# A change to a kernel

A Trainium2 kernel in Tile for eight cores. Each change is traced through the code before it is run; then its result is given, and at the end why.

## The inputs

From the reference program:

~~~python
D_MODEL = 2048
BATCH = 1
SEQ = 256
DEPTH = 1
MIX_WIDTH = D_MODEL
CONV_WIDTH = MIX_WIDTH // 2
CONV_GROUPS = 8
CONV_K = 3
ATTN_WIDTH = MIX_WIDTH - CONV_WIDTH
N_DIFF_HEADS = 8
DIFF_DK = ATTN_WIDTH // N_DIFF_HEADS // 2
DIFF_DV = 2 * DIFF_DK
FFN_DIM = 5632
Q_BLOCK = 128
EPS = 1e-6
IN_COLS = 3 * CONV_WIDTH + 3 * ATTN_WIDTH
kernel_name = "hybrid_conv_diffattn_macaron_block"
_drawn_inputs = setup_float32
def setup_float32(seed: int = 0) -> dict:
    key = jax.random.key(0)
    ks = jax.random.split(key, 20)
    f32 = jnp.float32
    def w(k, shape, fan_in):
        return jax.random.normal(k, shape, f32) * fan_in ** -0.5
    def gain(k, shape):
        return 1.0 + 0.05 * jax.random.normal(k, shape, f32)
    return {
        "x": jax.random.normal(ks[0], (BATCH, SEQ, D_MODEL), f32),
        "ffn1_norm": gain(ks[1], (DEPTH, D_MODEL)),
        "ffn1_w_gate": w(ks[2], (DEPTH, D_MODEL, FFN_DIM), D_MODEL),
        "ffn1_w_up": w(ks[3], (DEPTH, D_MODEL, FFN_DIM), D_MODEL),
        "ffn1_w_down": w(ks[4], (DEPTH, FFN_DIM, D_MODEL), FFN_DIM),
        "mix_norm": gain(ks[5], (DEPTH, D_MODEL)),
        "w_in": w(ks[6], (DEPTH, D_MODEL, IN_COLS), D_MODEL),
        "conv_w": w(ks[7], (DEPTH, CONV_K, CONV_WIDTH), CONV_K),
        "lambda_q1": 0.1 * jax.random.normal(ks[8], (DEPTH, DIFF_DK), f32),
        "lambda_k1": 0.1 * jax.random.normal(ks[9], (DEPTH, DIFF_DK), f32),
        "lambda_q2": 0.1 * jax.random.normal(ks[10], (DEPTH, DIFF_DK), f32),
        "lambda_k2": 0.1 * jax.random.normal(ks[11], (DEPTH, DIFF_DK), f32),
        "subln_w": gain(ks[12], (DEPTH, DIFF_DV)),
        "w_out": w(ks[13], (DEPTH, MIX_WIDTH, D_MODEL), MIX_WIDTH),
        "ffn2_norm": gain(ks[14], (DEPTH, D_MODEL)),
        "ffn2_w_gate": w(ks[15], (DEPTH, D_MODEL, FFN_DIM), D_MODEL),
        "ffn2_w_up": w(ks[16], (DEPTH, D_MODEL, FFN_DIM), D_MODEL),
        "ffn2_w_down": w(ks[17], (DEPTH, FFN_DIM, D_MODEL), FFN_DIM),
        "final_norm": gain(ks[18], (D_MODEL,)),
    }
def setup_float32(seed=0):
    import zlib
    import numpy as np
    out = dict(_drawn_inputs(seed))
    spreads = {}
    factors = {'lambda_k1': 8.0, 'lambda_q2': 8.0, 'subln_w': 2.925, 'ffn2_norm': 3.661}
    for name, (base, spread) in spreads.items():
        noise = np.random.default_rng([zlib.crc32(name.encode()), seed]).standard_normal(out[name].shape)
        drawn = base * np.exp(spread * noise) if base else spread * noise
        out[name] = __import__('jax').numpy.asarray(drawn.astype(out[name].dtype))
    for name, factor in factors.items():
        out[name] = (out[name] * factor).astype(out[name].dtype)
    return out
def setup_inputs():
    return {k: jnp.asarray(v).astype(jnp.bfloat16) for k, v in setup_float32(0).items()}
~~~

## The kernel

This version passes the check below. Parts that the changes do not touch are left out, as marked.

~~~python
import ml_dtypes
import numpy as np
from concourse import mybir
import concourse.bass as bass
ALL = [list(range(8))]
A8 = ("core_a", "core_b", "hbm")
F32 = mybir.dt.float32
BF = mybir.dt.bfloat16
I32 = mybir.dt.int32
ACTF = mybir.ActivationFunctionType
ALU = mybir.AluOpType
AX = mybir.AxisListType
ENG = mybir.EngineType
EPS = 1e-6
D = 2048
NK = 16
FF = 704
def input_shard_spec():
    return {
        "ffn1_w_gate": (None, None, A8),
        "ffn1_w_up": (None, None, A8),
        "ffn1_w_down": (None, A8, None),
        "w_in": (None, None, "core_a"),
        "w_out": (None, None, A8),
        "ffn2_w_gate": (None, None, A8),
        "ffn2_w_up": (None, None, A8),
        "ffn2_w_down": (None, None, A8),
    }
def _const_tables():
    t = np.zeros((128, 272), np.float32)
    t[:, 0:128] = np.eye(128)
    for p in range(128):
        t[p, 128 + p % 16] = 1.0
    q = np.arange(128)[:, None]
    k = np.arange(128)[None, :]
    t[:, 144:272] = np.where(k <= q, 0.0, -1e30)
    m = np.zeros((8, 128, 2), np.float32)
    m[:4, :, 0] = 1.0
    m[4:, :, 1] = 1.0
    return t.astype(ml_dtypes.bfloat16), m
class Event:
    def __init__(self):
        self.time = None
class Emitter:
    def __init__(self):
        self.t = 0.0
        self.c = 0.0
        self.eng = {}
        self.procs = []
        self.n = 0
    def spawn(self, gen, prio, at=None):
        self.n += 1
        self.procs.append([prio, self.n, self.t if at is None else at, gen])
    def left(self, more=0.0):
        return max(0.0, self.c + more - self.t)
    def run(self):
        while self.procs:
            def wake(p):
                if isinstance(p[2], Event):
                    return None if p[2].time is None else p[2].time
                return p[2]
            known = [(wake(p), p) for p in self.procs if wake(p) is not None]
            ready = [p for w, p in known if w <= self.t + 1e-9]
            if not ready:
                self.t = min(w for w, _ in known)
                continue
            p = min(ready, key=lambda p: (p[0], p[1]))
            self.c = self.t
            try:
                v = next(p[3])
            except StopIteration:
                self.procs.remove(p)
                continue
            p[2] = v if isinstance(v, Event) else self.t + v
class Timed:
    def __init__(self, em, eng, key, fixed, per):
        self.em, self.engine, self.key, self.fixed, self.per = em, eng, key, fixed, per
        em.eng[key] = 0.0
    def __getattr__(self, name):
        f = getattr(self.engine, name)
        def call(*a, **kw):
            r = f(*a, **kw)
            o = a[0] if a else kw["out"]
            if name == "tensor_reduce":
                o = a[1]
            n = 1
            for d in list(o.shape)[1:]:
                n *= int(d)
            em = self.em
            end = max(em.c + 0.12, em.eng[self.key]) + self.fixed + n * self.per
            em.eng[self.key] = em.c = end
            return r
        return call
HOP = 2.35
def kernel(tc, ins, outs):
    nc = tc.nc
    out = outs[0]
    em = Emitter()
    V = Timed(em, nc.vector, "V", 0.065, 1 / 960)
    S = Timed(em, nc.scalar, "S", 0.1, 1 / 1220)
    G, T = nc.gpsimd, nc.tensor
# ... lines 102 to 106 left out
    def sync_after(later, earlier):
        tc.add_manual_dep(later.ins, earlier.ins.name,
                          mybir.DependencyInfo(mybir.DependencyClass.Sync, mybir.DependencyReason.DATA),
                          reason="dma pacing")
# ... lines 111 to 117 left out
    ):
        def bank(h, name):
            print("PRED", name, round(em.t, 2))
            return pp.tile([128, 512], F32, tag=f"g{h}", name=name)
        def bank_bf(h, name):
            return pp.tile([128, 1024], BF, tag=f"g{h}", name=name)
        def obank(name):
            print("PRED", name, round(em.t, 2))
            return pp.tile([128, 512], F32, tag="o", name=name, bufs=2)
        def mm(o, lhsT, rhs, n, start, stop):
            T.matmul(o, lhsT=lhsT, rhs=rhs, start=start, stop=stop, skip_group_check=True)
            em.t += max(n, 50) / 1950.0
            em.c = em.t + 0.05
        def tr(o, in_, idn):
            T.transpose(o, in_, idn)
            em.t += 128 / 1950.0
            em.c = em.t + 0.05
        def hop():
            return em.left(HOP + (0.9 if clock[0] > em.c else 0.0))
        def until(t):
            return max(0.0, t - em.t)
        warm = cp.tile([128, 512], BF, name="warm")
        nc.vector.memset(warm[:], 0.0)
        tab = cp.tile([128, 272], BF, name="tab")
        vec1 = cp.tile([16, 128], BF, name="vec1")
# ... lines 143 to 145 left out
        ident = tab[:, 0:128]
        sel1 = tab[:, 128:144]
        cmask = tab[:, 144:272]
        big = [ap.tile([128, 6144], BF, name=f"big{h}") for h in range(2)]
        x_sb = [cp.tile([128, D], BF, name=f"x{h}") for h in range(2)]
# ... lines 151 to 154 left out
        fin_t = [ap.tile([128, 8, 129], F32, name=f"fin{h}") for h in range(2)]
# ... lines 156 to 162 left out
        def wload(out_ap, in_ap, nbytes, key=None, depth=3):
            d = nc.sync.dma_start(out=out_ap, in_=in_ap)
            if len(pace) >= depth + 6:
                sync_after(d, pace[-depth])
            pace.append(d)
            clock[0] += nbytes / 330e3
            if key is not None:
                arrive[key] = clock[0] + 1.0
            return d
        def load_gu(f, first=False):
# ... lines 173 to 175 left out
            for i in range(8):
                w = wp.tile([128, 2, 2, FF], BF, tag=f"gu{i}", name=f"gu{i}_{f}")
# ... lines 178 to 186 left out
        vecs = cp.tile([128, 128], BF, name="vecs")
# ... lines 188 to 195 left out
        selown = cp.tile([128, 16], BF, name="selown")
        nc.gpsimd.dma_start(out=selown[:], in_=tab_d[:, bass.ds(pid_g * 16, 16)])
        msk = cp.tile([128, 2], F32, name="msk")
        nc.gpsimd.dma_start(out=msk[:], in_=msk_d[bass.ds(pid_g, 1), :, :].rearrange("a p c -> (a p) c"))
        lamv = cp.tile([128, 4, 64], BF, name="lamv")
        for i, n in enumerate(["lambda_q1", "lambda_k1", "lambda_q2", "lambda_k2"]):
            nc.gpsimd.dma_start(out=lamv[:, i, :], in_=ins[n][:, :].to_broadcast([128, 64]))
        gfin = cp.tile([128, 256], BF, name="gfin")
        nc.gpsimd.dma_start(out=gfin[:],
                            in_=ins["final_norm"][bass.ds(pid_g * 256, 256)].unsqueeze(0).to_broadcast([128, 256]))
        wd1_t = wp.tile([128, 6, D], BF, tag="wd", name="wd1")
# ... lines 207 to 210 left out
        win = wp.tile([128, 4, 4, 3, 256], BF, name="win")
# ... lines 212 to 216 left out
        wo = wp.tile([128, 16, 256], BF, name="wo")
# ... lines 218 to 220 left out
        late = {}
        def load_wd2():
            w = wp.tile([128, 8, 6, 256], BF, tag="wd", name="wd2")
            v = ins["ffn2_w_down"][0]
            for r in range(8):
                wload(w[:, r, 0:5, :], v[r * FF:r * FF + 640, :].rearrange("(c p) n -> p c n", p=128), 128 * 5 * 512)
            wload(w[0:64, :, 5, :], v.rearrange("(r q) n -> q r n", q=FF)[640:704, :, :], 64 * 8 * 512, ("wd2", 0))
            return w
        ones_f = cp.tile([128, 128], F32, name="ones_f")
        nc.vector.memset(ones_f[:], 1.0)
        g1T = cp.tile([128, 16], F32, name="g1T")
        epsD = cp.tile([128, 1], F32, name="epsD")
        nc.vector.memset(epsD[:], EPS)
        gT = cp.tile([128, 32], F32, name="gT")
        sel25 = cp.tile([128, 16], BF, name="sel25")
        qz = [ap.tile([128, 2, 2, 128], BF, name=f"qz{h}") for h in range(2)]
        aT1 = [ap.tile([128, 6, 128], BF, tag=f"aT{h}", name=f"aT_{h}") for h in range(2)]
# ... lines 238 to 240 left out
        kT = ap.tile([128, 2, 256], BF, name="kT")
        u = ap.tile([128, 2, 258], BF, name="u")
        G.memset(u[:], 0.0)
        v_sb = [ap.tile([128, 2, 128], BF, name=f"v{h}") for h in range(2)]
        rB = {(n, h): ap.tile([128, 128], F32, name=f"rB_{n}{h}") for n in ("x", "f1", "mx") for h in range(2)}
        rc = {(n, h): ap.tile([128, 1], F32, name=f"rc_{n}{h}") for n in ("x", "mx") for h in range(2)}
        ssr = [ap.tile([8, 128], F32, name=f"ssr{h}") for h in range(2)]
        x2 = [ap.tile([128, 2, 128], F32, name=f"x2_{h}") for h in range(2)]
        xtok = [ap.tile([128, 256], F32, name=f"xtok{h}") for h in range(2)]
        xres = [ap.tile([128, 8, 2, 16], F32, name=f"xres{h}") for h in range(2)]
        def warmup(n):
            wb = obank("warm_ps")
            for i in range(n):
                T.matmul(wb[:, 0:256], lhsT=warm[:, 0:128], rhs=warm[:, 0:256], start=True, stop=True, skip_group_check=True)
        warmup(10)
        ps = bank_bf(1, "ps_vec1")
        T.transpose(ps[:, 0:16], vec1[:], ident[0:16, 0:16])
        V.tensor_copy(g1T[:], ps[:, 0:16])
        def rsqrt(dst, src, n, p, w, nm):
            xs = sp.tile([128, 16], F32, tag="nr_x", name=f"nrx_{nm}")[0:p, 0:w]
            t = sp.tile([128, 16], F32, tag="nr_t", name=f"nrt_{nm}")[0:p, 0:w]
            V.tensor_scalar(xs, src, 1.0 / n, EPS, op0=ALU.mult, op1=ALU.add)
            V.tensor_scalar(dst.bitcast(I32), xs.bitcast(I32), -0.5, float(0x5F3759DF), op0=ALU.mult, op1=ALU.add)
            for _ in range(2):
                V.tensor_tensor(t, dst, dst, op=ALU.mult)
                V.scalar_tensor_tensor(t, t, -0.5, xs, op0=ALU.mult, op1=ALU.mult)
                V.scalar_tensor_tensor(dst, t, 1.5, dst, op0=ALU.add, op1=ALU.mult)
        gmix = cp.tile([128, NK, 16], F32, name="gmix")
        lr = cp.tile([128, 8], F32, name="lr")
        nlam = cp.tile([128, 1], F32, name="nlam")
        subl = cp.tile([128, 1], F32, name="subl")
        cdiag = cp.tile([128, 3, 2, 128], BF, name="cdiag")
        identf = cp.tile([128, 128], F32, name="identf")
        def late_consts():
            ps = pp.tile([128, 1024], BF, tag="o", name="ps_vec", bufs=2)
            T.transpose(ps[:, 0:128], vecs[:], ident)
            V.tensor_copy(gT[:], ps[:, 0:32])
            V.tensor_copy(gmix[:], gT[:, 0:16].unsqueeze(2).to_broadcast([128, NK, 16]))
            lp = sp.tile([128, 2, 64], F32, name="lp", bufs=1)
            V.tensor_tensor(lp[:, 0, :], lamv[:, 0, :], lamv[:, 1, :], op=ALU.mult)
            V.tensor_tensor(lp[:, 1, :], lamv[:, 2, :], lamv[:, 3, :], op=ALU.mult)
            V.tensor_reduce(lr[:, 0:2], lp[:], axis=AX.X, op=ALU.add)
            S.activation(lr[:, 2:4], lr[:, 0:2], ACTF.Exp)
            V.tensor_scalar(nlam[:], lr[:, 3:4], lr[:, 2:3], -0.2, op0=ALU.subtract, op1=ALU.add)
            V.tensor_scalar(subl[:], gT[:, 18:19], msk[:, 1:2], 0.8, op0=ALU.mult, op1=ALU.mult)
            for k in range(3):
                for i in range(2):
                    V.tensor_scalar(cdiag[:, k, i, :], ident, gT[:, 20 + 2 * k + i:21 + 2 * k + i], msk[:, 0:1],
                                    op0=ALU.mult, op1=ALU.mult)
            V.tensor_copy(identf[:], ident)
            V.tensor_scalar(sel25[:], sel1, 0.25, None, op0=ALU.mult)
        def spread(n, h):
            dg = sp.tile([128, 128], F32, tag="dgf", name=f"dgf_{n}{h}")
            V.tensor_scalar(dg[:], ident, rc[(n, h)][:, 0:1], None, op0=ALU.mult)
            yield em.left()
            b = obank(f"sp_{n}{h}")
            mm(b[:, 0:128], ones_f[:], dg[:], 512, True, True)
            V.tensor_copy(rB[(n, h)][:], b[:, 0:128])
        hT1 = {}
        ht_ready = {}
        def first_norm(h):
            x = x_sb[h]
            hT = sp.tile([128, NK, 128], BF, tag="part", bufs=3, name=f"hT1_{h}")
            hT1[h] = hT
            ss = sp.tile([128, 8], F32, tag="ss", name=f"ss{h}")
            for q4 in range(4):
                ps = bank_bf(h, f"psx{h}{q4}")
                for c in range(4):
                    c2 = q4 * 4 + c
                    tr(ps[:, c * 128:c * 128 + 128], x[:, c2 * 128:c2 * 128 + 128], ident)
                V.tensor_tensor(hT[:, 4 * q4:4 * q4 + 4, :], ps[:, 0:512].rearrange("p (c t) -> p c t", c=4),
                                g1T[:, 4 * q4:4 * q4 + 4].unsqueeze(2).to_broadcast([128, 4, 128]), op=ALU.mult)
                ht_ready[(h, q4)] = em.c
                if q4 % 2 == 0:
                    em.c = em.t
                    j1 = sp.tile([128, 512], F32, tag="th", name=f"j1{h}{q4}")
                    S.activation(j1[:].bitcast(BF), x[:, 512 * q4:512 * q4 + 1024], ACTF.Square, accum_out=ss[:, q4:q4 + 1])
                yield 0
            def stats():
                V.tensor_tensor(ss[:, 4:5], ss[:, 0:1], ss[:, 2:3], op=ALU.add)
                rsqrt(rc[("x", h)][:], ss[:, 4:5], D, 128, 1, f"x{h}")
                yield from spread("x", h)
            em.spawn(stats(), 0, at=em.t + 3.0)
        def swiglu_evac(g, u_, r, dst, p, w, nm):
            rb = r[0:p, :] if w == 128 else r[0:p, :].unsqueeze(1).to_broadcast([p, w // 128, 128])
            def v3(a):
                return a if w == 128 else a.rearrange("p (c t) -> p c t", t=128)
            tm = sp.tile([128, 512], F32, tag="tm", name=f"tm_{nm}")[0:p, 0:w]
            th = sp.tile([128, 512], F32, tag="th", name=f"th_{nm}")[0:p, 0:w]
            V.tensor_tensor(v3(tm), v3(g), rb, op=ALU.mult)
            S.activation(th, tm, ACTF.Tanh, scale=0.5)
            V.scalar_tensor_tensor(tm, th, 1.0, tm, op0=ALU.add, op1=ALU.mult)
            V.tensor_tensor(dst, v3(tm), v3(u_), op=ALU.mult)
        def gate_up1(h):
            w, aT, f = gu1, aT1[h], "ffn1"
            while (h, 3) not in ht_ready:
                yield 0.05
            t = hT1[h]
            r_ = rB[("x", h)]
            b0, b1, b2 = bank(h, f"g_f1{h}"), bank(h, f"u_f1{h}"), bank(h, f"t_f1{h}")
            b3 = obank(f"v_f1{h}")
            for k in range(NK):
                ta = max(arrive[(f, "gu", k // 2)], ht_ready[(h, k // 4)] + 0.1)
                if ta > em.t:
                    yield ta - em.t
                wk, r = w[k // 2][:, k % 2, :, :], t[:, k, :]
                for m in range(10):
                    if m < 8:
                        gu_, i = m // 4, m % 4
                        o, l = (b0, b1)[gu_][:, i * 128:i * 128 + 128], wk[:, gu_, i * 128:i * 128 + 128]
                    else:
                        i = m - 8
                        o, l = b2[:, i * 128:i * 128 + 128], wk[:, i, 512:640]
                    mm(o, l, r, 128, k == 0 and m in (0, 4, 8), k == NK - 1)
                    if m in (3, 7, 9):
                        yield 0
            c0 = em.c
            swiglu_evac(b0[:], b1[:], r_, aT[:, 0:4, :], 128, 512, f"a_f1{h}")
            em.c = c0
            swiglu_evac(b2[:, 0:128], b2[:, 128:256], r_, aT[:, 4, :], 128, 128, f"b_f1{h}")
            for k in range(NK):
                wk, r = w[k // 2][:, k % 2, :, :], t[:, k, :]
                for i in range(2):
                    mm(b3[64 * i:64 * i + 64, 0:128], wk[:, i, 640:704], r, 64, k == 0, k == NK - 1)
            swiglu_evac(b3[0:64, 0:128], b3[64:128, 0:128], r_, aT[0:64, 5, :], 64, 128, f"c_f1{h}")
            late[("a_ready", h)] = em.c
            yield 0
        def gate_up2(h, send):
            w, aT, f = late["gu"], aT1[h], "ffn2"
            t = hag2[h]
            r_ = rB[("mx", h)]
            for g in range(2):
                b = bank(h, f"gu{g}_f2{h}")
                for k in range(NK):
                    ta = arrive[(f, "gu", k // 2)]
                    if ta > em.t:
                        yield ta - em.t
                    wk, r = w[k // 2][:, k % 2, :, :], t[:, k // 2, (k % 2) * 128:(k % 2) * 128 + 128]
                    for gu_ in range(2):
                        for i in range(2):
                            c = 2 * g + i
                            mm(b[:, gu_ * 256 + i * 128:gu_ * 256 + i * 128 + 128], wk[:, gu_, c * 128:c * 128 + 128], r,
                               128, k == 0 and gu_ == 0 and i == 0, k == NK - 1)
                    yield 0
                swiglu_evac(b[:, 0:256], b[:, 256:512], r_, aT[:, 2 * g:2 * g + 2, :], 128, 256, f"g{g}_f2{h}")
            send(0)
            b = bank(h, f"gu2_f2{h}")
            for k in range(NK):
                wk, r = w[k // 2][:, k % 2, :, :], t[:, k // 2, (k % 2) * 128:(k % 2) * 128 + 128]
                for i in range(2):
                    mm(b[:, i * 128:i * 128 + 128], wk[:, i, 512:640], r, 128, k == 0 and i == 0, k == NK - 1)
                if k % 2:
                    yield 0
            swiglu_evac(b[:, 0:128], b[:, 128:256], r_, aT[:, 4, :], 128, 128, f"b_f2{h}")
            b3 = bank(h, f"gu3_f2{h}")
            for k in range(NK):
                wk, r = w[k // 2][:, k % 2, :, :], t[:, k // 2, (k % 2) * 128:(k % 2) * 128 + 128]
                for i in range(2):
                    mm(b3[64 * i:64 * i + 64, 0:128], wk[:, i, 640:704], r, 64, k == 0, k == NK - 1)
            swiglu_evac(b3[0:64, 0:128], b3[64:128, 0:128], r_, aT[0:64, 5, :], 64, 128, f"c_f2{h}")
            send(1)
            yield 0
        def down1(h, part):
            aT = aT1[h]
            r_ = rc[("x", h)][:, 0:1]
            def one(b, n, k):
                p = 64 if k == 5 else 128
                mm(b[:], aT[0:p, k, :], wd1_t[0:p, k, n * 512:n * 512 + 512], 512, k == 0, k == 5)
            def evac(b, n):
                sl = slice(n * 512, n * 512 + 512)
                if n == 3:
                    S.activation(part[:, 1536:1792], b[:, 0:256], ACTF.Copy, scale=r_)
                    V.tensor_scalar(part[:, 1792:2048], b[:, 256:512], r_, None, op0=ALU.mult)
                elif n == 1:
                    V.tensor_scalar(part[:, sl], b[:], r_, None, op0=ALU.mult)
                else:
                    S.activation(part[:, sl], b[:], ACTF.Copy, scale=r_)
            if h == 0:
                yield until(late[("a_ready", h)])
                bs = [bank(h, f"o{n}_f1{h}") for n in range(2)] + [obank(f"o{n}_f1{h}") for n in range(2, 4)]
                for k in range(4):
                    ta = arrive[("wd1", k)]
                    if ta > em.t:
                        yield ta - em.t
                    for n in range(4):
                        one(bs[n], n, k)
                        yield 0
                ta = arrive[("wd1", 5)]
                if ta > em.t:
                    yield ta - em.t
                for n in range(4):
                    one(bs[n], n, 4)
                    one(bs[n], n, 5)
                    evac(bs[n], n)
                    late[("p_ready", h)] = em.c
                    yield 0
            else:
                yield until(late[("a_ready", h)])
                for n in range(4):
                    b = obank(f"o{n}_f1{h}")
                    for k in range(6):
                        one(b, n, k)
                        if k % 2 == 1 and k < 5:
                            yield 0
                    evac(b, n)
                    late[("p_ready", h)] = em.c
                    yield 0
        with tc.collective(
            replica_groups=ALL,
            shared_outs=[t[:] for t in big + fin_t + ssr + xres] + [rB[("f1", h)][:] for h in range(2)],
            sems=20,
        ) as cc:
            sems = list(cc.sems)
            def xchg(dst, src, **kw):
                s1 = sems.pop()
                inc = cc.remote_dma_broadcast_einops(dst, src, remote_sem=s1, **kw)
                cc.wait_inc(s1, inc, acquire=[dst])
            def f1_exchange(h):
                nm = f"f1{h}"
                part = late[("part", h)]
                r = rcv[h]
                xchg(r, part[:], rearrange="R (S t) f -> S (R t) f")
                b = bank(h, f"red_{nm}")
                xs = x_sb[h]
                for c in range(NK):
                    mm(b[:, c * 16:c * 16 + 16], xs[:, c * 128:c * 128 + 128], selown[:], 16, c == 0, False)
                em.c = late[("p_ready", h)]
                yield hop()
                for c in range(NK):
                    mm(b[:, c * 16:c * 16 + 16], r[:, c * 128:c * 128 + 128], sel25[:], 16, False, c == NK - 1)
                hh = sp.tile([128, 256], BF, tag="hh", name=f"hh_{nm}")
                V.tensor_tensor(hh[:], b[:, 0:256], gmix[:].rearrange("p c t -> p (c t)"), op=ALU.mult)
                xchg(hag1[h], hh[:], repeat="R p f -> S p R f")
                c0 = em.c
                y = sp.tile([128, 256], F32, tag="y1", name=f"y_{nm}")
                V.tensor_copy(y[:], b[:, 0:256])
                sq = sp.tile([128, 256], F32, tag="sq", name=f"sq_{nm}")
                S.activation(sq[:], b[:, 0:256], ACTF.Square)
                rd = sp.tile([128, 16], F32, tag="rd", name=f"rd_{nm}")
                V.tensor_reduce(rd[:], sq[:].rearrange("p (c t) -> p t c", t=16), axis=AX.X, op=ALU.add)
                def stats():
                    yield 0
                    b2 = obank(f"st_{nm}")
                    mm(b2[:, 0:16], ones_f[:], rd[:], 100, True, True)
                    se = sp.tile([128, 16], F32, tag="se", name=f"se_{nm}")
                    rsqrt(se[:], b2[:, 0:16], D, 128, 16, nm)
                    xchg(rB[("f1", h)][:].rearrange("p (r t) -> p r t", r=8), se[:], repeat="R p f -> S p R f")
                    xchg(xres[h][:].rearrange("p r i t -> p r (i t)"), y[:].rearrange("p (s f) -> p s f", s=8),
                         rearrange="R p S f -> S p R f")
                em.spawn(stats(), 0, at=em.c)
                em.c = c0
                yield hop()
            def attn_head(h, i, fin, ob, vr):
# ... lines 494 to 496 left out
                for c2 in range(2):
                    o = sb[:, c2 * 256:c2 * 256 + nk]
                    mm(o, q[:, i, c2, :], kT[:, i, 0:nk], nk, c2 == 0, False)
                    mm(sb[:, c2 * 256 + nk - 128:c2 * 256 + nk], ident, cmask, 128, False, c2 == 1)
                mx = sp.tile([128, 8], F32, tag=f"mx{i}", name=f"mx{h}{i}")
                pr_ = sp.tile([128, 2, 256], BF, tag=f"pr{i}", name=f"pr{h}{i}", bufs=1)
                dg = sp.tile([128, 2, 128], BF, tag=f"dg{i}", name=f"dg{h}{i}", bufs=1)
                V.tensor_reduce(mx[:, 0:2], sb[:].rearrange("p (c k) -> p c k", c=2)[:, :, 0:nk], axis=AX.X, op=ALU.max,
                                negate=True)
                for c2 in range(2):
# ... lines 507 to 517 left out
                aTb = sp.tile([128, 2, 128], BF, tag=f"aTb{i}", name=f"aTb{h}{i}", bufs=1)
# ... lines 519 to 528 left out
            def mixer(h):
# ... lines 530 to 533 left out
                P0 = sp.tile([128, 2, 128], F32, tag="P0", name=f"P0_{h}")
                vT = sp.tile([128, 2, 128], BF, tag="vT", name=f"vT_{h}")
                ob = []
                tk = slice(h * 128, h * 128 + 128)
                vr = Event()
                fins = [Event(), Event()]
                def tile_mm(j, i, o, st):
                    ta = arrive[("win", j)]
                    if ta > em.t:
                        yield ta - em.t
                    for k in range(NK):
                        mm(o, win[:, k // 4, k % 4, j, i * 128:i * 128 + 128], t[:, :, k * 16:k * 16 + 16], 128,
                           st and k == 0, k == NK - 1)
                        if k % 4 == 3:
                            yield 0
                for i in range(2):
                    for j in range(2):
                        yield from tile_mm(j, i, pb[i][:, j * 128:j * 128 + 128], j == 0)
                    src = pb[i][:, 0:128]
                    for c2 in range(2):
                        pr = slice(64 * c2, 64 * c2 + 64)
                        V.scalar_tensor_tensor(q[pr, i, c2, :], src[pr, :], 0.125, r_[pr, :], op0=ALU.mult, op1=ALU.mult)
                    V.tensor_tensor(kT[:, i, tk], pb[i][:, 128:256], r_[:], op=ALU.mult)
                    em.spawn(attn_head(h, i, fins[i], ob, vr), 1 + h, at=em.c)
                    V.tensor_tensor(P0[:, i, :], src, r_[:], op=ALU.mult)
                for i in range(2):
                    yield from tile_mm(2, i, pb[2][:, i * 128:i * 128 + 128], i == 0)
                V.tensor_tensor(vT[:], pb[2][:, 0:256].rearrange("p (i t) -> p i t", i=2),
                                r_[:].unsqueeze(1).to_broadcast([128, 2, 128]), op=ALU.mult)
                yield em.left()
                pv = bank_bf(h, f"pv{h}")
                for i in range(2):
                    tr(pv[:, i * 128:i * 128 + 128], vT[:, i, :], ident)
                S.copy(v_sb[h][:], pv[:, 0:256].rearrange("p (i t) -> p i t", i=2))
                V.tensor_tensor(u[:, :, 2 + h * 128:130 + h * 128], kT[:, :, tk], vT[:], op=ALU.mult)
                vr.time = em.c
                yield em.left()
                bc = bank(h, f"cv{h}")
                for i in range(2):
                    for k in range(3):
                        mm(bc[:, i * 128:i * 128 + 128], cdiag[:, k, i, :],
                           u[:, i, h * 128 + k:h * 128 + k + 128], 128, i == 0 and k == 0, k == 2)
                yc = sp.tile([128, 256], F32, tag="yc", name=f"yc_{h}")
                V.tensor_tensor(yc[:], P0[:].rearrange("p i t -> p (i t)"), bc[:, 0:256], op=ALU.mult)
                for i in range(2):
                    yield fins[i]
                os_ = sp.tile([128, 256], BF, tag="os", name=f"os{h}")
                jq = sp.tile([128, 256], F32, tag="sq", name=f"jq{h}")
                st = sp.tile([128, 8], F32, tag="st", name=f"st{h}")
                ob = ob[0]
                for i in range(2):
                    S.activation(jq[:, i * 128:i * 128 + 128], ob[:, i * 128:i * 128 + 128], ACTF.Square,
                                 accum_out=st[:, i:i + 1])
                c0 = em.c
                S.copy(os_[:], ob[:, 0:256])
                em.c = c0
                rsqrt(st[:, 4:6], st[:, 0:2], 128, 128, 2, f"at{h}")
                dr = sp.tile([128, 2, 128], BF, tag="dr", name=f"dr{h}")
                for i in range(2):
                    V.tensor_scalar(dr[:, i, :], ident, st[:, 4 + i:5 + i], None, op0=ALU.mult)
                yield em.left()
                bt = bank(h, f"bt{h}")
                for i in range(2):
                    mm(bt[:, i * 128:i * 128 + 128], os_[:, i * 128:i * 128 + 128], dr[:, i, :], 128, i == 0, True)
                yT = sp.tile([128, 256], BF, tag="yT", name=f"yT{h}")
                V.scalar_tensor_tensor(yT[:], bt[:, 0:256], subl[:, 0:1], yc[:], op0=ALU.mult, op1=ALU.add)
                xchg(yag[h], yT[:], repeat="R p f -> S p R f")
                yield hop()
                bx = bank(h, f"wo{h}")
                for k in range(NK):
                    for i in range(2):
                        mm(bx[:, i * 128:i * 128 + 128], wo[:, k, i * 128:i * 128 + 128],
                           yag[h][:, k // 2, (k % 2) * 128:(k % 2) * 128 + 128], 128, k == 0 and i == 0, k == NK - 1)
                    if k % 4 == 3:
                        yield 0
# ... lines 609 to 611 left out
                hh = sp.tile([128, 256], BF, tag="hh", name=f"hh_mx{h}")
                V.tensor_scalar(hh[:, 0:128], x2[h][:, 0, :], gT[:, 16:17], None, op0=ALU.mult)
                S.activation(hh[:, 128:256], x2[h][:, 1, :], ACTF.Copy, scale=gT[:, 17:18])
                c0 = em.c
                xchg(hag2[h], hh[:], repeat="R p f -> S p R f")
                sq = sp.tile([128, 256], F32, tag="sq", name=f"sq_mx{h}")
                S.activation(sq[:], x2[h][:].rearrange("p i t -> p (i t)"), ACTF.Square)
                def stats():
                    b = obank(f"ssp{h}")
                    for i in range(2):
                        mm(b[0:1, 0:128], ones_f[:, 0:1], sq[:, i * 128:i * 128 + 128], 512, i == 0, i == 1)
                    row = sp.tile([1, 128], F32, tag="row", name=f"row{h}")
                    V.tensor_copy(row[:], b[0:1, 0:128])
                    xchg(ssr[h][:], row[:], repeat="R t f -> S (R t) f")
                    yield hop()
                    b = obank(f"ssc{h}")
                    mm(b[:, 0:1], ssr[h][:], ones_f[0:8, 0:1], 64, True, True)
                    rsqrt(rc[("mx", h)][:], b[:, 0:1], D, 128, 1, f"mx{h}")
                    yield from spread("mx", h)
                    yield 1.0
                    b = obank(f"xt{h}")
                    for i in range(2):
                        T.transpose(b[:, i * 128:i * 128 + 128], x2[h][:, i, :], identf[:])
                    S.copy(xtok[h][:], b[:, 0:256])
                    V.tensor_scalar(rc[("mx", h)][:], rc[("mx", h)][:], 0.25, None, op0=ALU.mult)
                em.spawn(stats(), 0, at=em.c)
                em.c = c0
                yield hop()
            gu1_done = [Event(), Event()]
            dn1_done = [Event(), Event()]
            gu2_done = [Event(), Event()]
            def half(h):
                em.spawn(first_norm(h), 1 + h, at=3.4 + 4.5 * h)
                yield 3.6 + 4.5 * h
                yield from gate_up1(h)
                gu1_done[h].time = em.t
                if h == 1:
                    clock[0] = max(clock[0], em.t)
                    late["gu"] = load_gu("ffn2")
                part = sp.tile([128, D], BF, tag="part", bufs=3, name=f"part_f1{h}")
                late[("part", h)] = part
                yield from down1(h, part)
                if h == 1:
                    clock[0] = max(clock[0], em.t)
                    late["wd"] = load_wd2()
                yield from f1_exchange(h)
                yield from mixer(h)
                def send(piece):
                    c = slice(0, 4) if piece == 0 else slice(4, 6)
                    dst = aag[h][:, :, 0:512] if piece == 0 else aag[h][:, :, 512:768]
                    xchg(dst, aT1[h][:, c, :].rearrange("p c t -> p (c t)"), repeat="R p f -> S p R f")
                yield from gate_up2(h, send)
                gu2_done[h].time = em.t
                if h == 0:
                    yield gu2_done[1]
                yield max(0.0, arrive[("wd2", 0)] - em.t)
                if h == 1:
                    nc.scalar.preload_act_table(ACTF.Sqrt)
                w = late["wd"]
                bd = obank(f"dn{h}")
                for c in range(6):
                    p = 64 if c == 5 else 128
                    for r in range(8):
                        mm(bd[:, 0:256], aag[h][0:p, r, c * 128:c * 128 + 128], w[0:p, r, c, :], 256,
                           c == 0 and r == 0, c == 5 and r == 7)
                        if r % 4 == 3:
                            yield 0
                x3 = sp.tile([128, 256], F32, tag="y1", name=f"x3_{h}")
                V.scalar_tensor_tensor(x3[:], bd[:, 0:256], rc[("mx", h)][:, 0:1], xtok[h][:], op0=ALU.mult, op1=ALU.add)
                msg = sp.tile([128, 129], F32, tag="msg", name=f"msg{h}")
                jq = sp.tile([128, 256], F32, tag="sq", name=f"jf{h}")
                S.activation(jq[:], x3[:], ACTF.Square, accum_out=msg[:, 128:129])
                V.tensor_tensor(msg[:, 0:128].bitcast(BF), x3[:], gfin[:], op=ALU.mult)
                f = fin_t[h]
                xchg(f[:], msg[:], repeat="R p f -> S p R f")
                yield hop()
                rf = sp.tile([128, 4], F32, tag="rf", name=f"rf{h}")
                V.tensor_reduce(rf[:, 0:1], f[:, :, 128:129].rearrange("p r f -> p (r f)"), axis=AX.X, op=ALU.add)
                S.activation(rf[:, 1:2], rf[:, 0:1], ACTF.Sqrt, scale=1.0 / D, bias=epsD[:, 0:1])
                V.reciprocal(rf[:, 2:3], rf[:, 1:2])
                fo = sp.tile([128, 8, 256], BF, tag="part", bufs=3, name=f"fo{h}")
# ... lines 693 to 699 left out
            def consts():
                yield 14.0
                late_consts()
# ... lines 703 to 707 left out
~~~

## The check

Each version is built for the chip and then run in the instruction-level simulator with its race detector on. The run must end, and the outputs must be finite and agree with the reference within bounds. A version can fail by a data race, a semaphore race, a deadlock, NaN or inf, wrong values, a read of memory that it has not written, or a refusal by the build. The simulator fills memory that was never written with NaN and refuses most reads of bytes that still belong to an earlier tile. Tile gives a tile its slot at its first write; tiles of one tag take their slots in the order in which the code first writes them, while other ready work may be reordered; a deadlock over slots is found when the kernel is built.

## Change 1, to the kernel above

~~~diff
--- before.py
+++ after.py
@@ -51,6 +51,8 @@
     def spawn(self, gen, prio, at=None):
         self.n += 1
         self.procs.append([prio, self.n, self.t if at is None else at, gen])
+    def prio(self, v):
+        self.cur[0] = v
     def left(self, more=0.0):
         return max(0.0, self.c + more - self.t)
     def run(self):
@@ -66,6 +68,7 @@
                 continue
             p = min(ready, key=lambda p: (p[0], p[1]))
             self.c = self.t
+            self.cur = p
             try:
                 v = next(p[3])
             except StopIteration:
@@ -252,19 +255,25 @@
             wb = obank("warm_ps")
             for i in range(n):
                 T.matmul(wb[:, 0:256], lhsT=warm[:, 0:128], rhs=warm[:, 0:256], start=True, stop=True, skip_group_check=True)
-        warmup(10)
-        ps = bank_bf(1, "ps_vec1")
-        T.transpose(ps[:, 0:16], vec1[:], ident[0:16, 0:16])
-        V.tensor_copy(g1T[:], ps[:, 0:16])
+        warmup(12)
+        def load_g1():
+            ps = bank_bf(1, "ps_vec1")
+            T.transpose(ps[:, 0:16], vec1[:], ident[0:16, 0:16])
+            V.tensor_copy(g1T[:], ps[:, 0:16])
         def rsqrt(dst, src, n, p, w, nm):
             xs = sp.tile([128, 16], F32, tag="nr_x", name=f"nrx_{nm}")[0:p, 0:w]
             t = sp.tile([128, 16], F32, tag="nr_t", name=f"nrt_{nm}")[0:p, 0:w]
             V.tensor_scalar(xs, src, 1.0 / n, EPS, op0=ALU.mult, op1=ALU.add)
+            yield em.left()
             V.tensor_scalar(dst.bitcast(I32), xs.bitcast(I32), -0.5, float(0x5F3759DF), op0=ALU.mult, op1=ALU.add)
+            yield em.left()
             for _ in range(2):
                 V.tensor_tensor(t, dst, dst, op=ALU.mult)
+                yield em.left()
                 V.scalar_tensor_tensor(t, t, -0.5, xs, op0=ALU.mult, op1=ALU.mult)
+                yield em.left()
                 V.scalar_tensor_tensor(dst, t, 1.5, dst, op0=ALU.add, op1=ALU.mult)
+                yield em.left()
         gmix = cp.tile([128, NK, 16], F32, name="gmix")
         lr = cp.tile([128, 8], F32, name="lr")
         nlam = cp.tile([128, 1], F32, name="nlam")
@@ -308,6 +317,8 @@
                 for c in range(4):
                     c2 = q4 * 4 + c
                     tr(ps[:, c * 128:c * 128 + 128], x[:, c2 * 128:c2 * 128 + 128], ident)
+                if h == 0 and q4 == 0:
+                    load_g1()
                 V.tensor_tensor(hT[:, 4 * q4:4 * q4 + 4, :], ps[:, 0:512].rearrange("p (c t) -> p c t", c=4),
                                 g1T[:, 4 * q4:4 * q4 + 4].unsqueeze(2).to_broadcast([128, 4, 128]), op=ALU.mult)
                 ht_ready[(h, q4)] = em.c
@@ -318,10 +329,14 @@
                 yield 0
             def stats():
                 V.tensor_tensor(ss[:, 4:5], ss[:, 0:1], ss[:, 2:3], op=ALU.add)
-                rsqrt(rc[("x", h)][:], ss[:, 4:5], D, 128, 1, f"x{h}")
+                yield from rsqrt(rc[("x", h)][:], ss[:, 4:5], D, 128, 1, f"x{h}")
                 yield from spread("x", h)
             em.spawn(stats(), 0, at=em.t + 3.0)
-        def swiglu_evac(g, u_, r, dst, p, w, nm):
+        def swiglu_evac(*a):
+            ev = Event()
+            em.spawn(swiglu_gen(ev, *a), 0, at=em.c)
+            return ev
+        def swiglu_gen(ev, g, u_, r, dst, p, w, nm):
             rb = r[0:p, :] if w == 128 else r[0:p, :].unsqueeze(1).to_broadcast([p, w // 128, 128])
             def v3(a):
                 return a if w == 128 else a.rearrange("p (c t) -> p c t", t=128)
@@ -329,8 +344,10 @@
             th = sp.tile([128, 512], F32, tag="th", name=f"th_{nm}")[0:p, 0:w]
             V.tensor_tensor(v3(tm), v3(g), rb, op=ALU.mult)
             S.activation(th, tm, ACTF.Tanh, scale=0.5)
+            yield em.left()
             V.scalar_tensor_tensor(tm, th, 1.0, tm, op0=ALU.add, op1=ALU.mult)
             V.tensor_tensor(dst, v3(tm), v3(u_), op=ALU.mult)
+            ev.time = em.c
         def gate_up1(h):
             w, aT, f = gu1, aT1[h], "ffn1"
             while (h, 3) not in ht_ready:
@@ -354,17 +371,19 @@
                     mm(o, l, r, 128, k == 0 and m in (0, 4, 8), k == NK - 1)
                     if m in (3, 7, 9):
                         yield 0
-            c0 = em.c
-            swiglu_evac(b0[:], b1[:], r_, aT[:, 0:4, :], 128, 512, f"a_f1{h}")
-            em.c = c0
-            swiglu_evac(b2[:, 0:128], b2[:, 128:256], r_, aT[:, 4, :], 128, 128, f"b_f1{h}")
+            evs = [swiglu_evac(b0[:], b1[:], r_, aT[:, 0:4, :], 128, 512, f"a_f1{h}")]
+            evs.append(swiglu_evac(b2[:, 0:128], b2[:, 128:256], r_, aT[:, 4, :], 128, 128, f"b_f1{h}"))
             for k in range(NK):
                 wk, r = w[k // 2][:, k % 2, :, :], t[:, k, :]
                 for i in range(2):
                     mm(b3[64 * i:64 * i + 64, 0:128], wk[:, i, 640:704], r, 64, k == 0, k == NK - 1)
-            swiglu_evac(b3[0:64, 0:128], b3[64:128, 0:128], r_, aT[0:64, 5, :], 64, 128, f"c_f1{h}")
-            late[("a_ready", h)] = em.c
-            yield 0
+            evs.append(swiglu_evac(b3[0:64, 0:128], b3[64:128, 0:128], r_, aT[0:64, 5, :], 64, 128, f"c_f1{h}"))
+            for e in evs:
+                yield e
+        def after(evs, f, *a):
+            for e in evs if isinstance(evs, tuple) else (evs,):
+                yield e
+            f(*a)
         def gate_up2(h, send):
             w, aT, f = late["gu"], aT1[h], "ffn2"
             t = hag2[h]
@@ -382,8 +401,8 @@
                             mm(b[:, gu_ * 256 + i * 128:gu_ * 256 + i * 128 + 128], wk[:, gu_, c * 128:c * 128 + 128], r,
                                128, k == 0 and gu_ == 0 and i == 0, k == NK - 1)
                     yield 0
-                swiglu_evac(b[:, 0:256], b[:, 256:512], r_, aT[:, 2 * g:2 * g + 2, :], 128, 256, f"g{g}_f2{h}")
-            send(0)
+                ev = swiglu_evac(b[:, 0:256], b[:, 256:512], r_, aT[:, 2 * g:2 * g + 2, :], 128, 256, f"g{g}_f2{h}")
+            em.spawn(after(ev, send, 0), 0)
             b = bank(h, f"gu2_f2{h}")
             for k in range(NK):
                 wk, r = w[k // 2][:, k % 2, :, :], t[:, k // 2, (k % 2) * 128:(k % 2) * 128 + 128]
@@ -391,14 +410,14 @@
                     mm(b[:, i * 128:i * 128 + 128], wk[:, i, 512:640], r, 128, k == 0 and i == 0, k == NK - 1)
                 if k % 2:
                     yield 0
-            swiglu_evac(b[:, 0:128], b[:, 128:256], r_, aT[:, 4, :], 128, 128, f"b_f2{h}")
+            ev1 = swiglu_evac(b[:, 0:128], b[:, 128:256], r_, aT[:, 4, :], 128, 128, f"b_f2{h}")
             b3 = bank(h, f"gu3_f2{h}")
             for k in range(NK):
                 wk, r = w[k // 2][:, k % 2, :, :], t[:, k // 2, (k % 2) * 128:(k % 2) * 128 + 128]
                 for i in range(2):
                     mm(b3[64 * i:64 * i + 64, 0:128], wk[:, i, 640:704], r, 64, k == 0, k == NK - 1)
-            swiglu_evac(b3[0:64, 0:128], b3[64:128, 0:128], r_, aT[0:64, 5, :], 64, 128, f"c_f2{h}")
-            send(1)
+            ev2 = swiglu_evac(b3[0:64, 0:128], b3[64:128, 0:128], r_, aT[0:64, 5, :], 64, 128, f"c_f2{h}")
+            em.spawn(after((ev1, ev2), send, 1), 0)
             yield 0
         def down1(h, part):
             aT = aT1[h]
@@ -416,7 +435,6 @@
                 else:
                     S.activation(part[:, sl], b[:], ACTF.Copy, scale=r_)
             if h == 0:
-                yield until(late[("a_ready", h)])
                 bs = [bank(h, f"o{n}_f1{h}") for n in range(2)] + [obank(f"o{n}_f1{h}") for n in range(2, 4)]
                 for k in range(4):
                     ta = arrive[("wd1", k)]
@@ -435,7 +453,6 @@
                     late[("p_ready", h)] = em.c
                     yield 0
             else:
-                yield until(late[("a_ready", h)])
                 for n in range(4):
                     b = obank(f"o{n}_f1{h}")
                     for k in range(6):
@@ -483,7 +500,7 @@
                     b2 = obank(f"st_{nm}")
                     mm(b2[:, 0:16], ones_f[:], rd[:], 100, True, True)
                     se = sp.tile([128, 16], F32, tag="se", name=f"se_{nm}")
-                    rsqrt(se[:], b2[:, 0:16], D, 128, 16, nm)
+                    yield from rsqrt(se[:], b2[:, 0:16], D, 128, 16, nm)
                     xchg(rB[("f1", h)][:].rearrange("p (r t) -> p r t", r=8), se[:], repeat="R p f -> S p R f")
                     xchg(xres[h][:].rearrange("p r i t -> p r (i t)"), y[:].rearrange("p (s f) -> p s f", s=8),
                          rearrange="R p S f -> S p R f")
@@ -587,7 +604,7 @@
                 c0 = em.c
                 S.copy(os_[:], ob[:, 0:256])
                 em.c = c0
-                rsqrt(st[:, 4:6], st[:, 0:2], 128, 128, 2, f"at{h}")
+                yield from rsqrt(st[:, 4:6], st[:, 0:2], 128, 128, 2, f"at{h}")
                 dr = sp.tile([128, 2, 128], BF, tag="dr", name=f"dr{h}")
                 for i in range(2):
                     V.tensor_scalar(dr[:, i, :], ident, st[:, 4 + i:5 + i], None, op0=ALU.mult)
@@ -626,7 +643,7 @@
                     yield hop()
                     b = obank(f"ssc{h}")
                     mm(b[:, 0:1], ssr[h][:], ones_f[0:8, 0:1], 64, True, True)
-                    rsqrt(rc[("mx", h)][:], b[:, 0:1], D, 128, 1, f"mx{h}")
+                    yield from rsqrt(rc[("mx", h)][:], b[:, 0:1], D, 128, 1, f"mx{h}")
                     yield from spread("mx", h)
                     yield 1.0
                     b = obank(f"xt{h}")
@@ -654,12 +671,15 @@
                 if h == 1:
                     clock[0] = max(clock[0], em.t)
                     late["wd"] = load_wd2()
+                em.prio(0)
                 yield from f1_exchange(h)
+                em.prio(1 + h)
                 yield from mixer(h)
                 def send(piece):
                     c = slice(0, 4) if piece == 0 else slice(4, 6)
                     dst = aag[h][:, :, 0:512] if piece == 0 else aag[h][:, :, 512:768]
                     xchg(dst, aT1[h][:, c, :].rearrange("p c t -> p (c t)"), repeat="R p f -> S p R f")
+                em.prio(5 + h)
                 yield from gate_up2(h, send)
                 gu2_done[h].time = em.t
                 if h == 0:
~~~

### Trace

1. The diff, hunk by hunk.
 - `Emitter.prio` and `self.cur = p`: host-side emission order only.
 - `warmup(12)`: two more matmuls into `warm_ps` (tag `o`). `load_g1()` wraps the `ps_vec1` transpose (tag `g1`) and the write of `g1T`.
 - `rsqrt` becomes a generator with 8 yields (tags `nr_x`, `nr_t`).
 - `first_norm` calls `load_g1()` for h=0, q4=0.
 - `swiglu_evac` spawns `swiglu_gen` and returns an `Event` (tags `tm`, `th`; PSUM reads; `aT` writes).
 - `gate_up1` collects three events and yields them. `down1` loses its `a_ready` waits.
 - `gate_up2` spawns `after(...)` for both sends.
 - Five `rsqrt` callers use `yield from`. `half` changes priority to 0, then 1+h, then 5+h.

2. Tile derives dependencies from the order in which instructions are written. The central question is whether some reader is now emitted before its writer. The virtual clock decides that, and `run` picks the lowest (priority, number) among the ready processes.

3. `self.cur` is the list whose generator is running. `em.prio` is called only in the body of `half`, so it alters that process's own `p[0]`. A yielded `Event` with `time` None is excluded from `known`, and `ev.time = em.c` makes it wake. The generators do run, since every caller of `rsqrt` shown uses `yield from`: x, f1, at, mx. No plain call remains.

4. `g1T`: the readers are the `V.tensor_tensor` lines in `first_norm`. h=0 starts at 3.4 and h=1 at 7.9. `load_g1()` precedes the first multiply in the same step, so the write is traced first. The transpose still targets a bf16 bank with a bf16 input, and its 16 columns are an even count. Closed.

5. `gate_up1`: does `down1` read `aT` before it is written? The three generators write `aT[:, 0:4]`, `aT[:, 4]` and `aT[0:64, 5]`. `for e in evs: yield e` holds the parent until each `ev.time` is set, which happens after the last V line. This replaces both removed `until(a_ready)` waits. `rB[("x", h)]` is written by `spread`, which starts 3.0 after the norm; the slower `rsqrt` adds about 2. The 160 matmuls at 0.066 take over 10 before any evacuation. Closed by that length.

6. `rB[("f1", h)]`: stats start about 1.34 after `c0`. The 8 steps of width 16 cost about 0.2 each, rounded up to the mixer's 0.26 boundaries once it runs, so `xchg` is traced near c0+3.3. The mixer wakes at c0+2.35 or later and runs 32 matmuls (2.1) before its first use at about c0+4.45. The margin is about 1 when V is free.

7. `rB[("mx", h)]` is tighter. Let s be the start of `gate_up2`, whose k steps take 4·128/1950 = 0.263 each. Stats resume at s+1.32, which is boundary 6. The eight yields of `rsqrt` cost about 0.19 each, hence one boundary each: boundary 14. `spread`'s `dg` takes 0.318, two boundaries, so the `rB` copy is emitted at boundary 16.
 The reader is the first V line of `swiglu_gen`. It is spawned after k=15 (boundary 16), but half emits four more matmuls before yielding, so it runs at boundary 17. Stats also have a smaller number and win a tie. The order holds, with about one boundary spare when V is idle.

8. Can V traffic from the other half consume that spare? For h=0 the other half runs its mixer at priority 2, ahead of `gate_up2(0)` at 5, so its matmuls hold back the reader as well as advance the clock. For h=1, half 0 at 5 goes ahead of 6. A burst of V work with little PE work remains the danger. Parts of `attn_head` and `mixer` are left out, so this is not settled; no printed line shows the inversion.

9. `send(0)` waits only for `ev` of g=1 yet reads `aT[:, 0:4]`, which includes g=0's columns. Both generators have priority 0, g=0 has the lower number, and S end times are monotone, so g=0's second half is traced before g=1's. Closed by `min(ready, key=...)`.

10. Does the final matmul loop read `aag[h]` before the sends are traced? For h=0, `yield gu2_done[1]` puts it far later. For h=1, `gate_up2` ends with `yield 0` while `ev2`'s process wakes 0.05 later, so the loop may begin first.
 `send(0)`: g=1's evacuation lasts about 1.8, within the `gu2` and `gu3` banks together, so it is traced before c=0. `send(1)`: two V operations and a tanh take about 1.2. c=0..3 are 32 matmuls of 256 columns, 0.131 each, 4.2 in total, with a yield every 0.52. So `send(1)` is traced well before c=4 reads columns 512:768.

11. Semaphores: each half calls `xchg` for r, hag1, rB, xres, yag, hag2, ssr, two sends and fin: 10, so 20 for two halves, equal to `sems=20`. Every pop feeds its own broadcast and wait, and the printed emission logic has no core-dependent branch.

12. Slots. In `gate_up2` the banks of one tag are gu0..gu3; gu0's evacuation depends on `rB`, not on gu3. Swiglu generators take `tm` then `th` in one step, so no crossed holding arises. In `rsqrt`, `nr_t` is first written later than `nr_x`. A cycle would need a late call to overtake while earlier ones hold every `nr_x` slot; the calls are far apart. `y` and `se` are held longer but are released by their `xchg` lines, which need no later tile of their tags.

13. Engine operands keep their forms: every V and S line has the same tensors and dtypes. The Trainium skill's PSUM page wants any two engines on one bank × quadrant kept apart; the delayed PSUM reads stay tracked tile accesses, so later bank users wait for release.

14. Weighing: no certain fault was found. The riskiest access is the `rB[("mx", h)]` read in the first `gate_up2` evacuation, closed by stats' priority 0 and the four matmuls emitted before `swiglu_gen` can run. If that order were lost, the multiply would meet unwritten memory. The forecast is a pass.

Verdict before the run: it passes the check (chance of passing: 72 in 100).

### Result

The version deadlocked.

~~~text
concourse.bass_interp.DeadlockException: Deadlock detected!
Tile tm_c_f10_673 (needed by I-675, InstTensorTensor from kernel.py::85) is waiting for a slot of tag 'tm' of pool 'sp' (bufs=2); all of that tag's slots are held by tm_a_f10_661, tm_b_f10_665.
Tile gu0_ffn2_878 (needed by I-879, InstDMACopy from kernel.py::167) is waiting for a slot of tag 'gu0' of pool 'wp' (bufs=1); all of that tag's slots are held by gu0_ffn1_130.
If the tiles on a line above must be live at the same time, raise bufs= for their tag or give some of them another tag.
Core 0, ins I-676, InstActivation from kernel.py::85 deadlocked waiting for instruction I-675, InstTensorTensor from kernel.py::85 to complete in instruction I-676
Core 0, ins I-697, InstTensorScalarPtr from kernel.py::85 deadlocked waiting for instruction I-675, InstTensorTensor from kernel.py::85 to start in instruction I-697
Core 0, ins I-706, InstTensorTensor from kernels/tile_own_62a6ec925f
~~~

## Trying a fix

The first line says that `tm_c_f10_673`, first written by V's I-675, needs a slot of tag `tm` (bufs=2) while `tm_a_f10_661` and `tm_b_f10_665` hold both. Each spawned `swiglu_gen` emits its multiply and tanh, then yields `em.left()`. For a that is about 1.3 (512 columns on V, then on S), but c is spawned at 0.05 after the last matmul. So c's multiply is emitted before the last uses of both `tm` tiles. V keeps that order: I-697, likely a's or b's resumed operation, waits for I-675 to start, and I-675 waits for its slot. The `yield em.left()` in `swiglu_gen` set it off. The `gu0` line is likely a follow-on; the last line is cut. With two slots a repair must keep at most two evacuations open, over both halves, `gate_up2` and tag `th` too; a gate in `swiglu_gen` covers every caller.

~~~diff
--- before.py
+++ after.py
@@ -49,4 +49,5 @@
         self.procs = []
         self.n = 0
+        self.open = 0
     def spawn(self, gen, prio, at=None):
         self.n += 1
@@ -341,4 +342,7 @@
             def v3(a):
                 return a if w == 128 else a.rearrange("p (c t) -> p c t", t=128)
+            while em.open > 1:
+                yield 0.05
+            em.open += 1
             tm = sp.tile([128, 512], F32, tag="tm", name=f"tm_{nm}")[0:p, 0:w]
             th = sp.tile([128, 512], F32, tag="th", name=f"th_{nm}")[0:p, 0:w]
@@ -349,4 +353,5 @@
             V.tensor_tensor(dst, v3(tm), v3(u_), op=ALU.mult)
             ev.time = em.c
+            em.open -= 1
         def gate_up1(h):
             w, aT, f = gu1, aT1[h], "ffn1"
~~~

A third evacuation now emits nothing until an open one has emitted its last reads of `tm` and `th`, so two slots suffice and no SBUF is added. Events still fire only after the `aT` writes. The new risk is that `v_f1` keeps a slot of tag `o` longer, while `down1` of half 0 writes two more tiles of that tag; its 16 matmuls of 512 columns leave about 4.2 before any evacuation. The left-out lines may hide another cycle. Chance of passing: 77 in 100.

The patched version read memory that it had not written, or went out of bounds.

~~~text
concourse.bass_interp.WorkerFailure: Worker process crashed during simulation: 4 (exit code 1), 5 (exit code 1), 7 (exit code 1), 8 (exit code 1)
Worker 4 raised RuntimeError: Attempt to read data for sbuf tensor rB_f11_220 (id: 47) accessed memory that's uninitialized
(The other workers' errors are in this exception's `raised`, and on stderr.)
~~~

### A second try, on top of the first

The deadlock is gone; a fault that it hid now shows. Worker 4 reads `rB_f11_220`, which is `rB[("f1", 1)]`, unwritten. The `xchg` in `stats` of `f1_exchange` fills it, and only reads traced after its `wait_inc` wait. The mixer, whose left-out `r_` is likely this tile, first reads it 32 matmuls (2.1) after a hop of 2.35 or more. `stats` starts about 1.34 after `c0` and makes eight `rsqrt` yields, each stretched by half 0's work on V; the margin of about 1 in step 6 assumed V free. The new yields in `rsqrt` set it off. Events set once the producer is traced close this at any V load. The same time-only ordering is printed for `rB` of x and mx, `xtok` with the scaled `rc`, and `send(1)` before the `aag` reads.

~~~diff
--- before.py
+++ after.py
@@ -307,4 +307,6 @@
             mm(b[:, 0:128], ones_f[:], dg[:], 512, True, True)
             V.tensor_copy(rB[(n, h)][:], b[:, 0:128])
+            rdy[(n, h)].time = em.t
+        rdy = {(n, h): Event() for n in ("x", "f1", "mx", "tok", "snd") for h in range(2)}
         hT1 = {}
         ht_ready = {}
@@ -377,4 +379,5 @@
                     if m in (3, 7, 9):
                         yield 0
+            yield rdy[("x", h)]
             evs = [swiglu_evac(b0[:], b1[:], r_, aT[:, 0:4, :], 128, 512, f"a_f1{h}")]
             evs.append(swiglu_evac(b2[:, 0:128], b2[:, 128:256], r_, aT[:, 4, :], 128, 128, f"b_f1{h}"))
@@ -407,4 +410,5 @@
                                128, k == 0 and gu_ == 0 and i == 0, k == NK - 1)
                     yield 0
+                yield rdy[("mx", h)]
                 ev = swiglu_evac(b[:, 0:256], b[:, 256:512], r_, aT[:, 2 * g:2 * g + 2, :], 128, 256, f"g{g}_f2{h}")
             em.spawn(after(ev, send, 0), 0)
@@ -510,4 +514,5 @@
                     xchg(xres[h][:].rearrange("p r i t -> p r (i t)"), y[:].rearrange("p (s f) -> p s f", s=8),
                          rearrange="R p S f -> S p R f")
+                    rdy[("f1", h)].time = em.t
                 em.spawn(stats(), 0, at=em.c)
                 em.c = c0
@@ -572,4 +577,5 @@
                     for j in range(2):
                         yield from tile_mm(j, i, pb[i][:, j * 128:j * 128 + 128], j == 0)
+                    yield rdy[("f1", h)]
                     src = pb[i][:, 0:128]
                     for c2 in range(2):
@@ -657,4 +663,5 @@
                     S.copy(xtok[h][:], b[:, 0:256])
                     V.tensor_scalar(rc[("mx", h)][:], rc[("mx", h)][:], 0.25, None, op0=ALU.mult)
+                    rdy[("tok", h)].time = em.t
                 em.spawn(stats(), 0, at=em.c)
                 em.c = c0
@@ -685,4 +692,6 @@
                     dst = aag[h][:, :, 0:512] if piece == 0 else aag[h][:, :, 512:768]
                     xchg(dst, aT1[h][:, c, :].rearrange("p c t -> p (c t)"), repeat="R p f -> S p R f")
+                    if piece:
+                        rdy[("snd", h)].time = em.t
                 em.prio(5 + h)
                 yield from gate_up2(h, send)
@@ -693,4 +702,6 @@
                 if h == 1:
                     nc.scalar.preload_act_table(ACTF.Sqrt)
+                yield rdy[("tok", h)]
+                yield rdy[("snd", h)]
                 w = late["wd"]
                 bd = obank(f"dn{h}")
~~~

Each guarded reader is now traced only after its producer, whatever the load on V. No event waits on its own reader, and the last two waits stand before `bd` takes a slot of tag `o`, so `xt` cannot be shut out by them. No tile or semaphore is added; the count stays 20. The waits move emission points, so a slot cycle through the left-out parts of `mixer` or `attn_head` remains possible, and the final values have not been seen yet. Chance of passing: 77 in 100.

The patched version passed the check.

The runs confirm the slot cycle and the unwritten `rB[("f1", 1)]` behind it; nothing was run on a chip. That `r_` is this tile rests on left-out lines. The patch cures both faults; it keeps a third evacuation from being open beside two others, which the two slots of `tm` could not hold anyway. The first try named a risk over tag `o` in `down1`; for half 0's own `v_f1` there is none, because `for e in evs: yield e` holds `down1` until the last read of `v_f1` is emitted. More buffers for `tm` and `th` were another place to mend. The events for `x`, `mx`, `tok` and `snd` were not tested alone, so their need is unproven.

## Why change 1 failed

Two rules decide the case. By the check's rule a tile takes its slot at its first write, and the slot comes back only after its last use. That use must not stand, by engine order or by a chain of dependencies, behind a first write that waits for the same slot; here both are on V. Before the change `swiglu_evac` ran inline, so each evacuation was emitted whole before the next began.

The second fault follows from step 2's rule: a read is ordered after a write only if the write is traced first. A wait declared for `rB[("f1", h)]` covers only reads traced later. Before the change `rsqrt` had no yields, so `stats` went from its statistics matmul to that `xchg` in one step of `run`, and V's load could not let the mixer in between.

On a chip. The build stops while the instructions are being ordered, so no program exists and nothing reaches a chip.

The trace in hindsight. Step 12 went wrong: "Swiglu generators take `tm` then `th` in one step, so no crossed holding arises." It looked for a cycle between two tags and did not count tiles open within one tag, although a generator keeps `tm` across `yield em.left()`. The printed code showed three spawns before the first `yield e`. The default buffer count of `sp` is not in the printed code; the message gives 2 for `tm`.

Step 9 did follow the resume order, but only for the data read by `send(0)`; it did not ask the same of the slots.

Step 6 left the second fault open: its margin of about 1 held only "when V is free". Step 8 asked what V traffic does to such a margin, but only for `rB[("mx", h)]`, and step 14 named that tile as the riskiest. The run showed the inversion on `rB[("f1", 1)]`. In the patched version the readers wait for events instead of relying on times.

Two counts were also wrong, without bearing on the result. Step 1 speaks of five `rsqrt` callers, but the diff changes four, the ones that step 3 lists. Step 10 gives the last evacuation two V operations, but `swiglu_gen` issues three, which with the tanh take about 1.28.

To carry over. When an inline helper becomes a generator with yields, count the pool tiles of each tag open at once against its buffers, in the emitted order of the engine that must release them. Then see that the code itself, for example through an event, has every reader of its result traced after the write, since a margin of estimated time does not ensure that.
